# A change to a kernel

A Trainium2 kernel in Tile. Each change is traced through the code before it is run; then its result is given, and at the end why.

## The inputs

From the reference program:

~~~python
D_MODEL = 2048
BATCH = 1
SEQ = 512
DEPTH = 1
CHUNK = 64
PLE_DIM = 256
DN_HEADS = 16
DN_HEAD_DIM = 128
DN_WIDTH = DN_HEADS * DN_HEAD_DIM
SHORT_CONV = 4
CONV_CH = D_MODEL
CONV_KERNEL = 31
N_BRANCHES = 2
EPS = 1e-6
IN_SIZES = (3 * DN_WIDTH,
            DN_WIDTH,
            DN_HEADS,
            DN_HEADS,
            2 * CONV_CH,
            CONV_CH,
            N_BRANCHES * D_MODEL)
IN_COLS = sum(IN_SIZES)
kernel_name = "hybrid_gdn_conformer_streaming_block"
_drawn_inputs = setup_inputs
def setup_inputs(seed: int = 0) -> dict:
    key = jax.random.key(seed)
    ks = jax.random.split(key, 24)
    f32 = jnp.float32
    nrm = lambda k, shape, s: jax.random.normal(k, shape, f32) * s
    gain = lambda k, shape: 1.0 + 0.05 * jax.random.normal(k, shape, f32)
    dt = jnp.exp(jax.random.uniform(ks[7], (DEPTH, DN_HEADS), f32, np.log(1e-3), np.log(1e-1)))
    return {
        "x": nrm(ks[0], (BATCH, SEQ, D_MODEL), 1.0),
        "p": nrm(ks[1], (DEPTH, BATCH, SEQ, PLE_DIM), 1.0),
        "g_pre": gain(ks[2], (DEPTH, D_MODEL)),
        "w_in": nrm(ks[3], (DEPTH, D_MODEL, IN_COLS), D_MODEL ** -0.5),
        "b_gate": nrm(ks[4], (DEPTH, N_BRANCHES * D_MODEL), 0.02),
        "w_conv_qkv": nrm(ks[5], (DEPTH, SHORT_CONV, 3 * DN_WIDTH), SHORT_CONV ** -0.5),
        "a_log": jnp.log(jax.random.uniform(ks[6], (DEPTH, DN_HEADS), f32, 1.0, 16.0)),
        "dt_bias": dt + jnp.log(-jnp.expm1(-dt)),
        "g_dn_out": gain(ks[8], (DEPTH, DN_HEAD_DIM)),
        "w_dw": nrm(ks[9], (DEPTH, CONV_KERNEL, CONV_CH), CONV_KERNEL ** -0.5),
        "b_dw": nrm(ks[10], (DEPTH, CONV_CH), 0.02),
        "ln_g": gain(ks[11], (DEPTH, CONV_CH)),
        "ln_b": nrm(ks[12], (DEPTH, CONV_CH), 0.02),
        "w_br_a": nrm(ks[13], (DEPTH, DN_WIDTH, D_MODEL), DN_WIDTH ** -0.5),
        "w_br_b": nrm(ks[14], (DEPTH, CONV_CH, D_MODEL), CONV_CH ** -0.5),
        "w_out": nrm(ks[15], (DEPTH, D_MODEL, D_MODEL), D_MODEL ** -0.5),
        "g_post": gain(ks[16], (DEPTH, D_MODEL)),
        "w_ple_gate": nrm(ks[17], (DEPTH, D_MODEL, D_MODEL), D_MODEL ** -0.5),
        "w_ple_proj": nrm(ks[18], (DEPTH, PLE_DIM, D_MODEL), PLE_DIM ** -0.5),
        "g_ple": gain(ks[19], (DEPTH, D_MODEL)),
    }
def setup_inputs(seed=0):
    import zlib
    import numpy as np
    out = dict(_drawn_inputs(seed))
    spreads = {}
    factors = {'b_gate': 8.0, 'b_dw': 4.292, 'ln_g': 3.024, 'ln_b': 8.0}
    for name, (base, spread) in spreads.items():
        noise = np.random.default_rng([zlib.crc32(name.encode()), seed]).standard_normal(out[name].shape)
        drawn = base * np.exp(spread * noise) if base else spread * noise
        out[name] = __import__('jax').numpy.asarray(drawn.astype(out[name].dtype))
    for name, factor in factors.items():
        out[name] = (out[name] * factor).astype(out[name].dtype)
    return out
~~~

## The kernel

This version passes the check below. Parts that the changes do not touch are left out, as marked.

~~~python
from collections import deque
from contextlib import ExitStack
import numpy as np
import concourse.bass as bass
import concourse.tile as tile
from concourse import mybir
F32 = mybir.dt.float32
F32R = mybir.dt.float32r
AF = mybir.ActivationFunctionType
ALU = mybir.AluOpType
AX = mybir.AxisListType.X
P = 128
T = 512
NTT = T // P
D = 2048
NK = D // P
NH = 16
CHUNK = 64
EPS = 1e-6
PLE = 256
TAPS = 31
LOP = 23
HP = 4
CP = 6
QKV_TILES = 48
Z_TILE0 = 48
BA_TILE = 64
# ... lines 28 to 30 left out
V_GPRE = 0
V_CONV = V_GPRE + NK
V_DW = V_CONV + QKV_TILES * 4
V_BG = V_DW + NK * TAPS
V_BDW = V_BG + 32
V_LNG = V_BDW + NK
V_LNB = V_LNG + NK
V_GDN = V_LNB + NK
V_ALOG = V_GDN + 1
V_DT = V_ALOG + NH
V_COLS = V_DT + NH
C_ID = 0
C_SWAP = 128
C_CUM = 256
C_BLK = 384
C_HALF0 = 512
C_HALF1 = 640
C_ONES = 768
C_TRI = 896
C_VI = 960
C_COLS = 1216
# ... lines 52 to 70 left out
def _body(ctx, tc, A, out):
    nc = tc.nc
    PSUM = bass.MemoryType.PSUM
    mm = nc.tensor.matmul
    const = ctx.enter_context(tc.tile_pool(name="const", bufs=1, side="right"))
    rawp = ctx.enter_context(tc.tile_pool(name="rawp", bufs=3, side="right"))
    ring = ctx.enter_context(tc.tile_pool(name="ring", bufs=4))
    hpool = ctx.enter_context(tc.tile_pool(name="hpool", bufs=32))
    slots = ctx.enter_context(tc.tile_pool(name="slots", bufs=21, side="right"))
    small = ctx.enter_context(tc.tile_pool(name="small", bufs=2, side="right"))
    dram = ctx.enter_context(tc.tile_pool(name="dram", bufs=1, space=bass.MemoryType.DRAM))
    cst = const.tile([P, C_COLS], F32, name="cst")
    vec = const.tile([P, V_COLS], F32, name="vec")
    nc.sync.dma_start(cst[:, 0:P], A["consts"][:, 0:P])
    ident = cst[:, C_ID:C_ID + P]
    half_c = const.tile([P, 8], F32, name="half_c")
    nc.gpsimd.memset(half_c, 0.5)
    mhalf_c = const.tile([P, 8], F32, name="mhalf_c")
    nc.gpsimd.memset(mhalf_c, -0.5)
    pin = tc.keep_in_program_order
    def cc(col, n=P):
        return cst[:, col:col + n]
    def vv(col, n=1):
        return vec[:, col:col + n]
    prep_src = deque()
    prepped = deque()
    def prep():
        if not prep_src:
            return
        src = prep_src.popleft()
        raw = rawp.tile([P, 1024], F32, tag="raw", name="raw", bufs=3)
        nc.sync.dma_start(raw, src)
        for q in range(2):
            rq = raw[:, q * T:(q + 1) * T]
            w = ring.tile([P, 1024], F32R, tag="w", name="w")
# ... lines 106 to 109 left out
    def next_piece():
        while len(prepped) < 3 and prep_src:
            prep()
        return prepped.popleft()
    jobs = deque()
    active = []
    def spawn(gen, period, key=None):
        active.append([gen, period, period, key])
    def tick():
        for a in list(active):
            a[2] -= 1
            if a[2] <= 0:
                steps = next(a[0], "end")
                if steps == "end":
                    active.remove(a)
                else:
                    a[2] = steps or a[1]
    def finish(key=None):
        while any(key is None or a[3] == key for a in active):
            for a in list(active):
                if (key is None or a[3] == key) and next(a[0], "end") == "end":
                    active.remove(a)
    def run_jobs():
        while jobs:
            jobs.popleft()()
    gps_ctx = ExitStack()
    gps = gps_ctx.enter_context(tc.tile_pool(name="gps", bufs=2, space=PSUM, side="right"))
    def w_in_tile(t):
        return A["w_in"][t]
    def gemm_cm(src, rhs, evac):
        if src is not None:
            prep_src.extend([src[0], src[1]])
        def job():
            ps = gps.tile([P, T], F32, tag="g", name="g")
            for qt in range(4):
                hi, lo = next_piece()
                for kk in range(4):
                    k = qt * 4 + kk
                    rh, rl = rhs[k]
                    wh = hi[:, kk * P:(kk + 1) * P]
                    wl = lo[:, kk * P:(kk + 1) * P]
                    mm(ps, wh, rh, start=(k == 0), stop=False)
                    tick()
                    mm(ps, wh, rl, start=False, stop=False)
                    tick()
                    mm(ps, wl, rh, start=False, stop=(k == NK - 1))
                    tick()
            evac(ps)
        jobs.append(job)
    hT = []
    pe_dram = dram.tile([4, NTT, P, T], F32, name="pe_dram")
    def embed_in():
        pT = []
        for k in range(2):
            pr = slots.tile([P, T], F32, tag="s", name="pr")
            nc.sync.dma_start(pr, A["pT"][k])
            ph = slots.tile([P, T], F32R, tag="s", name="ph")
            nc.scalar.copy(ph, pr)
            pl = slots.tile([P, T], F32R, tag="s", name="pl")
            nc.vector.tensor_tensor(pl, pr, ph.bitcast(F32), ALU.subtract)
            pT.append((ph, pl))
        return pT
    def embed(j, pT, xps):
        ps = [xps.tile([P, T], F32, tag="xp", name="e_ps") for _ in range(NTT)]
# ... lines 174 to 181 left out
        for tt in range(NTT):
            e = slots.tile([P, T], F32, tag="s", name="e_sb")
# ... lines 184 to 186 left out
    def load_x():
        with tc.tile_pool(name="xin", bufs=1) as xin, tc.tile_pool(name="xps", bufs=6, space=PSUM) as xps:
            xs = []
            H = D // 2
# ... lines 191 to 194 left out
            for tt in range(NTT):
                xt = xin.tile([P, D], F32, name=f"x{tt}")
# ... lines 197 to 202 left out
                ss = small.tile([P, 2], F32, tag="xss", name="xss")
                junk = xin.tile([P, H], F32, name="xjunk")
                for hf in range(2):
                    nc.scalar.activation(junk, xt[:, hf * H:(hf + 1) * H], AF.Square, accum_out=ss[:, hf:hf + 1])
                ms = small.tile([P, 1], F32, tag="xms", name="xms")
                nc.vector.tensor_tensor(ms, ss[:, 0:1], ss[:, 1:2], ALU.add)
                nc.vector.tensor_scalar(ms, ms, 1.0 / D, EPS, ALU.mult, ALU.add)
                rs = small.tile([P, 1], F32, tag="xrs", name="xrs")
# ... lines 211 to 218 left out
            for k in range(NK):
                ps = xps.tile([P, T], F32, tag="xp", name="xp")
                for tt in range(NTT):
                    nc.tensor.transpose(ps[:, tt * P:(tt + 1) * P], xs[tt][:, k * P:(k + 1) * P], ident)
                hh = hpool.tile([P, T], F32R, tag="h", name="hh")
                hl = hpool.tile([P, T], F32R, tag="h", name="hl")
# ... lines 225 to 231 left out
    hd = heads_ctx.enter_context(tc.tile_pool(name="hd", bufs=2))
    wps = heads_ctx.enter_context(tc.tile_pool(name="wps", bufs=2, space=PSUM))
    sps = heads_ctx.enter_context(tc.tile_pool(name="sps", bufs=4, space=PSUM))
    hp1 = heads_ctx.enter_context(tc.tile_pool(name="hp1", bufs=1))
    TH = [P, NTT, NH]
    beta = hp1.tile(TH, F32, name="beta")
    neg_eg = hp1.tile(TH, F32, name="neg_eg")
    eg_sw = hp1.tile(TH, F32, name="eg_sw")
    ek = hp1.tile(TH, F32, name="ek")
    eS = hp1.tile([P, 2, NTT, NH], F32, name="eS")
    e_dram = dram.tile([NH // 2, P, 512], F32, name="e_dram")
    u_dram = dram.tile([NK, P, T], F32, name="u_dram")
    Tc = hp1.tile([P, 8, 64], F32, name="Tc")
    nc.gpsimd.memset(Tc, 0.0)
    VP = hp1.tile([P, 8, 2, 64], F32, name="VP")
    nc.gpsimd.memset(VP, 0.0)
    Xz = [[hp1.tile([P, P], F32, name=f"Xz{i}{par}") for par in range(2)] for i in range(2)]
    vz = [[hp1.tile([P, P], F32, name=f"vz{i}{par}") for par in range(2)] for i in range(2)]
# ... lines 250 to 253 left out
    def beta_decay(ps):
        sb = hd.tile([32, T], F32, tag="cv", name="ba_cm")
        nc.scalar.copy(sb, ps[0:32, :])
        yield
        pt = wps.tile([P, T], F32, tag="w", name="ba_t")
# ... lines 259 to 264 left out
        scratch = [slots.tile([P, 8, n], F32, tag="s", name="ba_s") for _ in range(2)]
        taken = [0]
        def tl(nm):
            taken[0] += 1
            return scratch[(taken[0] - 1) // 8][:, (taken[0] - 1) % 8, :]
# ... lines 270 to 276 left out
        ea = hp1.tile([P, NH], F32, name="ea")
# ... lines 278 to 298 left out
        g = hp1.tile(TH, F32, name="g_log")
# ... lines 300 to 303 left out
        pc = wps.tile([P, T], F32, tag="w", name="gc_ps")
# ... lines 305 to 309 left out
        gc = hp1.tile(TH, F32, name="gc")
# ... lines 311 to 321 left out
        pw = wps.tile([P, T], F32, tag="w", name="sw_ps")
        mm(pw[:, 0:n], cc(C_SWAP), eg, start=True, stop=True)
        nc.vector.tensor_copy(eg_sw.rearrange("p t h -> p (t h)"), pw[:, 0:n])
        blk = hp1.tile([P, P], F32R, name="blk")
        nc.vector.tensor_copy(blk, cc(C_BLK))
        gh = hp1.tile(TH, F32R, name="gh")
        nc.vector.tensor_copy(gh, g)
        gl = hp1.tile(TH, F32R, name="gl")
        nc.vector.tensor_tensor(gl, g, gh.bitcast(F32), ALU.subtract)
        tri = cst[:, C_TRI:C_TRI + 64].unsqueeze(1).unsqueeze(1).broadcast_to([P, 2, NTT, 64])
        for gi in range(NH // 2):
            tg = []
            for eng, src, tag in ((nc.vector, gh, "ke"), (nc.gpsimd, gl, "vh")):
                t = hd.tile([P, 2, NTT, 64], F32R, tag=tag, name="tg", bufs=2)
# ... lines 336 to 340 left out
            pr = wps.tile([P, T], F32, tag="w", name="r_ps")
# ... lines 342 to 344 left out
            ed = hd.tile([P, 2, NTT, 64], F32, tag="W", name="E_mk", bufs=1)
# ... lines 346 to 356 left out
    def conv4(ps, ct):
        y = hd.tile([P, T], F32, tag="cv", name="cv")
        w0 = V_CONV + ct * 4
        nc.scalar.activation(y, ps, AF.Copy, scale=vv(w0 + 3))
        for s in range(1, 4):
            nc.vector.scalar_tensor_tensor(y[:, s:], ps[:, 0:T - s], vv(w0 + 3 - s), y[:, s:], ALU.mult, ALU.add)
        return y
    hstate = [dict() for _ in range(NH)]
    def evac_k(h):
        def f(ps):
            y = conv4(ps, 16 + h)
            kc = hd.tile([P, T], F32, tag="kc", name="kc", bufs=2)
            nc.scalar.activation(kc, y, AF.Silu)
            kq = hd.tile([P, NTT, 4, 64], F32, tag="kq", name="kq", bufs=4)
            nc.gpsimd.tensor_copy(kq[:, :, 0::3, :], kc.rearrange("p (t x i) -> p t x i", x=2, i=64))
            hstate[h].update(kc=kc, kq=kq)
        return f
    def evac_q(h):
        def f(ps):
            y = conv4(ps, h)
            nc.scalar.activation(hstate[h]["kq"][:, :, 1:3, :], y.rearrange("p (t x i) -> p t x i", x=2, i=64), AF.Silu)
        return f
    def evac_v(h):
        def f(ps):
            y = conv4(ps, 32 + h)
            vc = hd.tile([P, T], F32, tag="vc", name="vc", bufs=2)
            nc.scalar.activation(vc, y, AF.Silu)
            hstate[h].update(vc=vc)
        return f
    def evac_z(h):
        def f(ps):
            z = hd.tile([P, T], F32, tag="za", name="za", bufs=3)
            nc.scalar.activation(z, ps, AF.Silu)
            hstate[h].update(z=z)
        return f
    def head_scan(g, hh, G):
# ... lines 393 to 396 left out
        O = hd.tile([P, NTT, P], F32, tag="O", name="O", bufs=2)
        S = None
        for c in range(8):
# ... lines 400 to 405 left out
            else:
                pa = sps.tile([P, P], F32, tag="s", name="psA")
# ... lines 408 to 412 left out
            pb = sps.tile([P, P], F32, tag="s", name="psB")
            mm(pb, VP[:, x, :, :].rearrange("p x i -> p (x i)"), X, start=True, stop=True)
            yield
            if c < 7:
                nc.scalar.activation(vt[a:a + 64, :], pb[a:a + 64, :], AF.Copy, scale=c_all[a:a + 64, x:x + 1])
                yield 2
                pS = sps.tile([P, P], F32, tag="s", name="psS")
                mm(pS, ke[:, tt, :], vt, start=True, stop=True)
                S2 = hd.tile([P, P], F32, tag="S", name="S", bufs=4)
# ... lines 422 to 425 left out
                S = S2
# ... lines 427 to 431 left out
        ms = hd.tile([P, NTT], F32, tag="ms", name="ms")
        junk = hd.tile([P, P], F32, tag="junk", name="junk", bufs=1)
# ... lines 434 to 436 left out
        rs = hd.tile([P, NTT], F32, tag="ors", name="ors")
        nc.vector.scalar_tensor_tensor(rs, ms, 1.0 / P, G["epsq"][:, hh * NTT:(hh + 1) * NTT], ALU.mult, ALU.add)
        rs2 = hd.tile([P, NTT], F32, tag="ors2", name="ors2")
# ... lines 440 to 446 left out
        po = wps.tile([P, NTT, 2, 64], F32, tag="w", name="po")
# ... lines 448 to 452 left out
        oa = slots.tile([P, T], F32, tag="s", name="oa")
# ... lines 454 to 458 left out
    def group(g):
        G = dict(ke=[], vh=[])
        E = hd.tile([P, 2, NTT, 64], F32, tag="E", name="E", bufs=1)
        nc.sync.dma_start(E.rearrange("p h t i -> p (h t i)"), e_dram[g])
        sk = hd.tile([P, 8], F32, tag="sk", name="sk")
        sq = hd.tile([P, 8], F32, tag="sq", name="sq")
        nk = hd.tile([P, 8], F32, tag="nk", name="nk")
        c_all = hd.tile([P, 8], F32, tag="c_all", name="c_all")
        W = hd.tile([P, 8, 2, 64], F32, tag="W", name="W", bufs=1)
        Ec = E.rearrange("p h t i -> p (h t) i")
        junk = hd.tile([P, P], F32, tag="junk", name="junk", bufs=1)
# ... lines 470 to 473 left out
        for hh, h, s4, kq, kc, vc in heads:
            pk = wps.tile([P, NTT, P], F32, tag="w", name="pk")
# ... lines 476 to 480 left out
            ke = hd.tile([P, NTT, P], F32, tag="ke", name="ke", bufs=2)
# ... lines 482 to 485 left out
            rk = hd.tile([P, NTT], F32, tag="rk", name="rk")
            nc.vector.reciprocal(rk, sk[:, s4])
            nc.vector.tensor_tensor(c_all[:, s4], rk, beta[:, :, h], ALU.mult)
            nc.gpsimd.tensor_tensor(Ec[:, s4, :], E[:, hh], c_all[:, s4].unsqueeze(2).broadcast_to([P, NTT, 64]), ALU.mult)
        for hh, h, s4, kq, kc, vc in heads:
            yield
            pq = wps.tile([P, NTT, P], F32, tag="w", name="pq")
# ... lines 493 to 497 left out
        for hh, h, s4, kq, kc, vc in heads:
            pv = wps.tile([P, NTT, P], F32, tag="w", name="pv")
# ... lines 500 to 502 left out
            vh = hd.tile([P, NTT, P], F32, tag="vh", name="vh", bufs=2)
            nc.vector.tensor_tensor(vh, pv, nk[:, s4].unsqueeze(2).broadcast_to([P, NTT, P]), ALU.mult)
            G["vh"].append(vh)
        yield
        pgs = []
        for hh, h, s4, kq, kc, vc in heads:
            pg = wps.tile([P, NTT, 2, 64], F32, tag="w", name="pg")
            for c in range(8):
                tt, par = divmod(c, 2)
                a = 64 * par
                pair = kq[:, tt, 0:2, :] if par == 0 else kq[:, tt, 3:1:-1, :]
                mm(pg[a:a + 64, tt, :, :], kq[:, tt, 3 * par, :], pair, start=True, stop=True)
            pgs.append(pg)
        yield 6
        for hh, h, s4, kq, kc, vc in heads:
            nc.vector.scalar_tensor_tensor(W[:, s4, 0, :], pgs[hh][:, :, 0, :], -1.0, Ec[:, s4, :], ALU.mult, ALU.mult)
            nc.vector.tensor_tensor(W[:, s4, 1, :], pgs[hh][:, :, 1, :], Ec[:, s4, :], ALU.mult)
        pe = wps.tile([P, T], F32, tag="w", name="pe")
        mm(pe[:, 0:8], cc(C_SWAP), sq, start=True, stop=True)
        epsq = hd.tile([P, 8], F32, tag="epsq", name="epsq")
        nc.vector.tensor_scalar(epsq, pe[:, 0:8], EPS, EPS * P, ALU.add, ALU.mult)
        G.update(epsq=epsq, c=c_all)
        U = W[:, :, 0, :]
        QK = W[:, :, 1, :]
        Ud = hd.tile([P, 32, 4, 8], F32, tag="Ud", name="Ud", bufs=1)
        for qd in range(4):
            r = slice(32 * qd, 32 * qd + 32)
            b = 32 * (qd % 2)
            nc.scalar.copy(Ud[r], U[r, :, b:b + 32].rearrange("p x s -> p s x").unsqueeze(2).broadcast_to([32, 32, 4, 8]))
        yield
        VT = hd.tile([P, 32, 8], F32, tag="VT", name="VT", bufs=1)
        nc.gpsimd.tensor_copy(VT.rearrange("p j i -> p (j i)"), cc(C_VI, 256))
        UT = hd.tile([P, 32, 32], F32, tag="UT", name="UT", bufs=1)
        UTf = UT.rearrange("p m j -> p (m j)")
# ... lines 537 to 539 left out
        prod = hd.tile([P, 256], F32, tag="prod", name="prod", bufs=1)
# ... lines 541 to 554 left out
        Vd = hd.tile([P, 8, 4, 8], F32, tag="Vd", name="Vd", bufs=1)
        nc.vector.transpose(Vd.rearrange("p i r x -> p (i r x)"), VT.rearrange("p j i -> p i j"))
        yield
        for qd in (0, 2, 1, 3):
            r = slice(32 * qd, 32 * qd + 32)
            b, par = 32 * (qd % 2), qd // 2
            dst = VP[r, :, par, b:b + 32]
# ... lines 562 to 564 left out
        pz = wps.tile([P, 8, 64], F32, tag="w", name="pz")
        py = wps.tile([P, 8, 32], F32, tag="w", name="py")
        for x in range(8):
            for a in (0, 64):
                mm(py[a + 32:a + 64, x, :], U[a:a + 32, x, 32:64], Tc[a:a + 32, x, 0:32], start=True, stop=True)
        for x in range(8):
            for a in (0, 64):
                mm(pz[a:a + 64, x, :], Tc[a:a + 64, x, :], QK[a:a + 64, x, :], start=True, stop=True)
        yield 6
        Y = hd.tile([P, 8, 32], F32, tag="Y", name="Y", bufs=1)
        for a in (0, 64):
            nc.scalar.copy(Y[a + 32:a + 64], py[a + 32:a + 64])
        for par in range(2):
            r = slice(64 * par, 64 * par + 64)
            nc.scalar.copy(VP[r, :, 1 - par, :], pz[r])
        yield 8
        pd = wps.tile([P, 8, 2, 32], F32, tag="w", name="pd")
        for x in range(8):
            for a in (0, 64):
                mm(pd[a:a + 32, x], Y[a + 32:a + 64, x, :], VP[a + 32:a + 64, x, :, 32:64], start=True, stop=True)
        yield 6
        for par in range(2):
            r = slice(64 * par, 64 * par + 32)
            nc.scalar.copy(VP[r, :, par, 32:64], pd[r, :, par, :])
            v = VP[r, :, 1 - par, 32:64]
            nc.vector.tensor_tensor(v, v, pd[r, :, 1 - par, :], ALU.add)
        yield
        scans = [head_scan(g, hh, G) for hh in range(2)]
        while scans:
            wait = None
            for s in list(scans):
                got = next(s, "end")
                if got == "end":
                    scans.remove(s)
                else:
                    wait = got
            yield wait
    for g in range(NH // 2):
        pair = (2 * g, 2 * g + 1)
        for h in pair:
            gemm_cm(w_in_tile(16 + h), hT, evac_k(h))
            gemm_cm(w_in_tile(h), hT, evac_q(h))
            gemm_cm(w_in_tile(32 + h), hT, evac_v(h))
        jobs.append(lambda g=g: spawn(group(g), HP, "heads"))
        for h in pair:
            gemm_cm(w_in_tile(Z_TILE0 + h), hT, evac_z(h))
    u_t = [None] * NK
    done = [0]
    acc = []
    sg_t = {}
    cpool = [slots, "s"]
    def evac_glu_b(i):
        def f(ps):
            sg = cpool[0].tile([P, T], F32, tag=cpool[1], name="sg")
            nc.scalar.activation(sg, ps, AF.Sigmoid)
            sg_t[i] = sg
        return f
    def dwconv(i, u):
        w0 = V_DW + i * TAPS
        y = cpool[0].tile([P, T], F32, tag=cpool[1], name="uc")
# ... lines 625 to 629 left out
        if i == 0:
            acc.append(slots.tile([P, T], F32, tag="s", name="acc"))
            nc.gpsimd.tensor_copy(acc[0], y)
        else:
            nc.gpsimd.tensor_tensor(acc[0], acc[0], y, ALU.add)
        nc.sync.dma_start(u_dram[i], y)
        done[0] += 1
    def evac_glu_a(i):
        def f(ps):
            u = sg_t.pop(i)
            nc.vector.tensor_tensor(u, ps, u, ALU.mult)
            spawn(dwconv(i, u), CP)
        return f
    def glu_pair(i):
        gemm_cm(w_in_tile(GLU_TILE0 + 16 + i), hT, evac_glu_b(i))
        gemm_cm(w_in_tile(GLU_TILE0 + i), hT, evac_glu_a(i))
    mixed = [None] * NK
    gate_b = [None] * NK
    def evac_gate(dst, i, col, pool=None):
        def f(ps):
            gt = (pool or slots).tile([P, T], F32, tag="s2" if pool else "s", name="gt")
            nc.scalar.activation(gt, ps, AF.Sigmoid, bias=vv(V_BG + col))
            dst[i] = gt
        return f
    def gate_a(i):
        gemm_cm(w_in_tile(GATE_TILE0 + i), hT, evac_gate(mixed, i, i))
# ... lines 656 to 662 left out
    lop = s2_ctx.enter_context(tc.tile_pool(name="lop", bufs=LOP))
    s2 = s2_ctx.enter_context(tc.tile_pool(name="s2", bufs=40 - LOP))
    cpool[:] = [s2, "s2"]
    def low(n, name, dt=F32R):
        return lop.tile([P, T], dt, tag="lop", name=name) if n < LOP else s2.tile([P, T], dt, tag="s2", name=name)
    oT = []
    def split_oa():
        for h in range(NH):
            oh = low(2 * h, "oh")
            nc.scalar.copy(oh, o_a[h])
            ol = low(2 * h + 1, "ol")
            nc.vector.tensor_tensor(ol, o_a[h], oh.bitcast(F32), ALU.subtract)
            oT.append((oh, ol))
            yield
    spawn(split_oa(), 7, "oa")
    def evac_ya(i):
        def f(ps):
            nc.vector.tensor_tensor(mixed[i], ps, mixed[i], ALU.mult)
        return f
    gate_a(4)
    glu_pair(1)
    jobs.append(lambda: finish("oa"))
    nglu = 2
    for i in range(NK):
        gemm_cm(A["w_br_a"][i], oT, evac_ya(i))
        if i + 5 < NK:
# ... lines 689 to 695 left out
    def layer_norm():
        while done[0] < NK:
            yield
        for i in range(NK):
            u_t[i] = s2.tile([P, T], F32, tag="s2", name="ur")
            nc.sync.dma_start(u_t[i], u_dram[i])
            yield
        pm = lps.tile([P, T], F32, tag="l", name="mean_ps")
        mm(pm, ones, acc[0], start=True, stop=True)
        mean = low(0, "mean", F32)
        nc.vector.tensor_scalar(mean, pm, 1.0 / D, None, ALU.mult)
        acc2 = low(0, "acc2", F32)
        for i in range(NK):
            u = u_t[i]
            (nc.gpsimd if i % 3 == 2 else nc.vector).tensor_tensor(u, u, mean, ALU.subtract)
            sq = low(0, "lsq", F32) if i else acc2
            nc.scalar.activation(sq, u, AF.Square)
            if i:
                (nc.vector if i % 2 else nc.gpsimd).tensor_tensor(acc2, acc2, sq, ALU.add)
            yield
        yield
        pvr = lps.tile([P, T], F32, tag="l", name="var_ps")
        for tt in range(NTT):
            mm(pvr[:, tt:tt + 1], acc2[:, tt * P:(tt + 1) * P], ones[:, 0:1], start=True, stop=True)
        yield
        var = lnp.tile([P, NTT], F32, name="var")
        nc.vector.tensor_scalar(var, pvr[:, 0:NTT], 1.0 / D, EPS, ALU.mult, ALU.add)
        rst = lnp.tile([P, NTT], F32, name="rst")
        nc.gpsimd.tensor_tensor(rst, var, mhalf_c[:, 0:NTT], ALU.pow)
        dg = low(0, "dg", F32)
        for tt in range(NTT):
# ... lines 727 to 729 left out
        prs = lps.tile([P, T], F32, tag="l", name="rstd_ps")
        mm(prs, ones, dg, start=True, stop=True)
        rstd = low(0, "rstd", F32)
        nc.scalar.copy(rstd, prs)
        yield
        for i in range(NK):
# ... lines 736 to 738 left out
            yield
            while zb[i] is None:
                yield
            nc.vector.tensor_tensor(u, u, zb[i], ALU.mult)
            uh = low(0, "uh")
            nc.scalar.copy(uh, u)
            ul = low(LOP if i < 33 - LOP else 0, "ul")
            nc.vector.tensor_tensor(ul, u, uh.bitcast(F32), ALU.subtract)
            uT[i] = (uh, ul)
            yield
    def evac_zb(i):
        def f(ps):
            z = low(0, "zb", F32)
            nc.scalar.activation(z, ps, AF.Silu)
            zb[i] = z
        return f
    jobs.append(lambda: spawn(layer_norm(), 10))
    for i in range(NK):
        gemm_cm(w_in_tile(ZB_TILE0 + i), hT, evac_zb(i))
    mixT = [None] * NK
    def evac_yb(i):
        def f(ps):
            gt = gate_b[i]
            nc.vector.tensor_tensor(gt, ps, gt, ALU.mult)
            m = mixed[i]
            nc.vector.tensor_tensor(m, m, gt, ALU.add)
            added.add(i)
        return f
    added = set()
    AW = {n: [None] * 4 for n in ("A11", "S1", "S2", "S3", "S4")}
    CC = [None] * 8
    Sf = {}
    LO, HI = slice(0, 256), slice(256, 512)
    def sw_split(pool, tag, src):
        hi = pool.tile([P, T], F32R, tag=tag, name="oph")
        nc.scalar.copy(hi, src)
        lo = pool.tile([P, T], F32R, tag=tag, name="opl")
        nc.vector.tensor_tensor(lo, src, hi.bitcast(F32), ALU.subtract)
        return hi, lo
    def halves(k2):
        for n in range(2):
            yield 2 * k2 + n, slice(n * 256, n * 256 + 256)
    def combine(k2):
        ah = hpool.tile([P, T], F32R, tag="h", name="ah")
        al = hpool.tile([P, T], F32R, tag="h", name="al")
        s1 = slots.tile([P, T], F32, tag="s", name="sf")
        for kk, c in halves(k2):
            while not (kk in added and kk + 8 in added):
                yield
            nc.vector.tensor_tensor(s1[:, c], mixed[kk][:, HI], mixed[kk + 8][:, HI], ALU.subtract)
            nc.scalar.copy(ah[:, c], mixed[kk][:, LO])
            nc.vector.tensor_tensor(al[:, c], mixed[kk][:, LO], ah[:, c].bitcast(F32), ALU.subtract)
            yield
        AW["A11"][k2] = (ah, al)
        AW["S1"][k2] = sw_split(hpool, "h", s1)
        yield
        s3_ = slots.tile([P, T], F32, tag="s", name="sf")
        s4 = slots.tile([P, T], F32, tag="s", name="sf")
        for kk, c in halves(k2):
            nc.vector.tensor_tensor(s3_[:, c], mixed[kk][:, LO], mixed[kk][:, HI], ALU.subtract)
            nc.vector.tensor_tensor(s1[:, c], s1[:, c], mixed[kk][:, LO], ALU.subtract)
        yield
        for kk, c in halves(k2):
            nc.vector.tensor_tensor(s4[:, c], mixed[kk + 8][:, LO], s1[:, c], ALU.add)
        AW["S2"][k2] = sw_split(slots, "s", s1)
        yield
        AW["S4"][k2] = sw_split(slots, "s", s4)
        Sf[k2] = s3_
        yield
# ... lines 808 to 810 left out
    def split_mixed():
        for k2 in range(4):
            yield from combine(k2)
    def split_s3():
        for k2 in range(4):
            AW["S3"][k2] = sw_split(s3, "s3", Sf.pop(k2))
            yield
    order = [k + 8 * n for k in range(8) for n in range(2)]
    AHEAD = 5
    def gate_b_tile(i, pool):
        gemm_cm(w_in_tile(GATE_TILE0 + 16 + i), hT, evac_gate(gate_b, i, 16 + i, pool))
    gate_b_tile(order[0], None)
    gate_b_tile(order[1], None)
    jobs.append(finish)
    for n in range(2, AHEAD):
        gate_b_tile(order[n], s2)
    for n, i in enumerate(order):
        if n + AHEAD < NK:
            gate_b_tile(order[n + AHEAD], s2)
        elif n + AHEAD == NK:
            jobs.append(lambda: spawn(mix, 6, "mix"))
        gemm_cm(A["w_br_b"][i], uT, evac_yb(i))
    mix = split_mixed()
    lnp_ctx = ExitStack()
    lnp = lnp_ctx.enter_context(tc.tile_pool(name="lnp", bufs=1))
    lps = lnp_ctx.enter_context(tc.tile_pool(name="lps", bufs=2, space=PSUM))
# ... lines 837 to 840 left out
    s3 = ctx.enter_context(tc.tile_pool(name="s3", bufs=20))
    fps = ctx.enter_context(tc.tile_pool(name="fps", bufs=8, space=PSUM))
    fsm = ctx.enter_context(tc.tile_pool(name="fsm", bufs=1))
    LOW, HIGH, ALL = (0, 1), (2, 3), (0, 1, 2, 3)
    SLOT, HP_, S3_ = (slots, "s"), (hpool, "h"), (s3, "s3")
    def unit(home, name, dt=F32):
        return home[0].tile([P, T], dt, tag=home[1], name=name)
    def bcast_row(src, j, home=S3_):
        t = unit(home, "grow")
        nc.scalar.dma_start(t, src[:, j * T:(j + 1) * T].broadcast_to([P, T]))
        return t
    def inv_rms(ss, tag):
        n = ss.shape[1]
        tot = fsm.tile([P, n], F32, name="tot" + tag)
        nc.vector.tensor_reduce(tot, ss, AX, ALU.add)
        nc.vector.tensor_scalar(tot, tot, 1.0 / D, EPS, ALU.mult, ALU.add)
        r = fsm.tile([P, n], F32, name="rms" + tag)
        nc.gpsimd.tensor_tensor(r, tot, mhalf_c[:, 0:n], ALU.pow)
        return r
    WO = A["w_out"]
    B11, B12, B22, B21 = range(4)
    entries = deque()
    sources = deque()
    pieces = deque()
    tb = {}
    count = [0]
    def load(jp, blk, q):
        loads[0] += 1
        if early[0] or loads[0] % 4:
            raw = rawp.tile([P, 1024], F32, tag="raw", name="raw", bufs=3)
        else:
            raw = s3.tile([P, 1024], F32, tag="rw", name="rw", bufs=1)
        nc.sync.dma_start(raw, WO[jp, blk, q])
        return raw
    early = [True]
    loads = [0]
    def acc(t, jp, blk, q):
        nc.gpsimd.dma_start(t, WO[jp, blk, q], accum_op=ALU.add)
    def e_a(jp, q):
        early[0] = jp == 0
        b11 = load(jp, B11, q)
        b12 = load(jp, B12, q)
        early[0] = False
        t = tb[q] = s3.tile([P, 1024], F32, tag="t", name="t", bufs=4)
        nc.vector.tensor_tensor(t, b11, b12, ALU.add)
        return [b11, t]
    def e_63(jp, q):
        acc(tb[q], jp, B22, q)
        return [tb[q], load(jp, B22, q)]
    def sum_t3(jp, q, b22):
        b12 = load(jp, B12, q)
        nc.vector.tensor_tensor(b12, b12, b22, ALU.add)
        return b12
    def e_b(jp, q):
        acc(tb[q], jp, B22, q)
        b22 = load(jp, B22, q)
        return [tb[q], sum_t3(jp, q, b22), b22]
    def e_p7(jp, q):
        return [sum_t3(jp, q, load(jp, B22, q))]
    def e_p2(jp, q):
        acc(tb[q], jp, B21, q)
        return [load(jp, B21, q)]
    def e_t(jp, q):
        return [tb[q]]
    def e_c(jp, q):
        return e_p2(jp, q) + [tb[q]]
    def split_piece():
        src = sources.popleft()
        n = count[0]
        count[0] += 1
        two = []
        for m in range(2):
            if n < 8:
                two.append(ring.tile([P, 1024], F32R, tag="w", name="wsp") if n % 3 < 2 else
                           s3.tile([P, 1024], F32R, tag="wx", name="wsp", bufs=5))
            elif n % 2 == 0:
                two.append(ring.tile([P, 1024], F32R, tag="w", name="wsp"))
            else:
                two.append(s3.tile([P, 1024], F32R, tag="wx", name="wsp", bufs=5))
        hi, lo = two
        nc.scalar.copy(hi, src)
        nc.vector.tensor_tensor(lo, src, hi.bitcast(F32), ALU.subtract)
        pieces.append((hi, lo))
    def next_piece_sw():
        ahead = 3 if count[0] < 10 else 4
        while len(pieces) < ahead and (sources or entries):
            while len(sources) < 2 and entries:
                sources.extend(entries.popleft()())
            split_piece()
        return pieces.popleft()
    OPND = {"P1": "A11", "Q5": "S1", "P7": "S3", "P6": "S2", "P3": "S4", "P2": "A12", "Q4": "A22"}
    def stage(entry, jp):
        for q in range(4):
            entries.append(lambda q=q: entry(jp, q))
    def mms(ps, pr, piece, q, t):
        wh, wl = piece
        for n in range(2):
            kk = 2 * q + n
            c = slice(n * T, n * T + T)
            lh, ll = mix_opnd(OPND[pr], kk, t)
            mm(ps, lh, wh[:, c], start=kk == 0, stop=False)
            mm(ps, lh, wl[:, c], start=False, stop=False)
            mm(ps, ll, wh[:, c], start=False, stop=kk == 7)
    def bank():
        return fps.tile([P, T], F32, tag="f", name="f")
    def run(products, side=None):
        ps = {}
        for q in range(4):
            for pr in products:
                piece = next_piece_sw()
                if q == 0:
                    ps[pr] = [bank() for _ in range(2)]
                for t in range(2):
                    mms(ps[pr][t], pr, piece, q, t)
                if side:
                    side()
        return ps
    def snap(home, ps):
        t = unit(home, "snap")
        nc.scalar.copy(t, ps)
        return t
    def add(dst, a, b):
        nc.vector.tensor_tensor(dst, a, b, ALU.add)
        return dst
    def minus(dst, a, b):
        nc.vector.tensor_tensor(dst, a, b, ALU.subtract)
        return dst
    x1 = [[None] * 4 for _ in range(NTT)]
    x1T = {}
    ssm = fsm.tile([P, NTT, 4], F32, name="ssm")
    ssp = fsm.tile([P, NTT, 5], F32, name="ssp")
    def rows(t, tt, j):
        return t[tt * P:(tt + 1) * P, j * T:(j + 1) * T]
    def out_fin(jp, gp):
        def f(tt, n, c):
            j = 2 * jp + n
            junk = unit(S3_, "fjunk")
            nc.scalar.activation(junk, c, AF.Square, accum_out=ssm[:, tt, j:j + 1])
            nc.vector.tensor_tensor(c, c, gp[n], ALU.mult)
            x1[tt][j] = c
        return f
    def mix_opnd(name, kk, t):
        if name in ("A12", "A22"):
            c = (256 if name == "A22" else 0) + t * P
            return [x[:, c:c + P] for x in CC[kk]]
        c = (kk % 2) * 256 + t * P
        return [x[:, c:c + P] for x in AW[name][kk // 2]]
    def x1_lhs(k, tt):
        b = (k % 2) * 256 + (tt % 2) * P
        return [t[:, b:b + P] for t in x1T[k // 2, tt // 2]]
    def load_x_again(tts, home):
        xr = {}
        for j in range(4):
            for tt in tts:
                xr[tt, j] = unit(home, "xr")
                nc.sync.dma_start(xr[tt, j], rows(A["x"], tt, j))
        return xr
    def post(tts, xr):
        rm = inv_rms(ssm[:, tts[0]:tts[0] + 2, :], f"m{tts[0]}")
        for j in range(4):
# ... lines 1001 to 1003 left out
            for k2 in (2 * j, 2 * j + 1):
                ps = fps.tile([P, T], F32, tag="f", name="x1t")
                for n in range(4):
                    k = 2 * k2 + n // 2
                    nc.tensor.transpose(ps[:, n * P:(n + 1) * P], x1[tts[n % 2]][j][:, (k % 4) * P:(k % 4 + 1) * P], ident)
                xh = unit(HP_, "xh", F32R)
                nc.scalar.copy(xh, ps)
                xl = unit(HP_, "xl", F32R)
                nc.vector.tensor_tensor(xl, ps, xh.bitcast(F32), ALU.subtract)
                x1T[k2, tts[0] // 2] = (xh, xl)
                yield
    def stepper(gen, n=1):
        def f(k=None):
            for _ in range(n):
                next(gen, None)
        return f
    def drain(gen):
        for _ in gen:
            pass
    for e, jp in ((e_a, 0), (e_b, 0), (e_c, 0), (e_a, 1), (e_63, 1), (e_p2, 1), (e_p7, 1), (e_t, 1)):
        stage(e, jp)
    def opening():
        yield from mix
        yield from split_s3()
    gen = opening()
    ps = run(("P1", "Q5"), stepper(gen, 2))
    drain(gen)
    s1 = [snap(S3_, x) for x in ps["P1"]]
    s5 = [snap(S3_, x) for x in ps["Q5"]]
    gp = [bcast_row(A["g_post"], j) for j in (0, 1)]
    fin = out_fin(0, gp)
    ps = run(("P6", "P7", "P3"))
    u2 = [add(unit(S3_, "u2"), ps["P6"][t], s1[t]) for t in range(2)]
    d = [minus(unit(S3_, "d"), s5[t], u2[t]) for t in range(2)]
    u3 = [add(u2[t], ps["P7"][t], u2[t]) for t in range(2)]
    for t in range(2):
        fin(t, 1, add(d[t], ps["P3"][t], d[t]))
        fin(2 + t, 1, minus(s5[t], s5[t], u3[t]))
    ps = run(("P2", "Q4"))
    for t in range(2):
        fin(t, 0, add(s1[t], ps["P2"][t], s1[t]))
    for t in range(2):
        fin(2 + t, 0, add(u3[t], ps["Q4"][t], u3[t]))
    ps = run(("P1", "Q5"))
    s1 = [snap(SLOT, x) for x in ps["P1"]]
    s5 = [snap(SLOT, x) for x in ps["Q5"]]
    gp = [bcast_row(A["g_post"], j) for j in (2, 3)]
    fin = out_fin(1, gp)
    xr = load_x_again(LOW, HP_)
    ps = run(("P6", "P3"))
    u2 = [add(unit(SLOT, "u2"), ps["P6"][t], s1[t]) for t in range(2)]
    for t in range(2):
        d = minus(unit(SLOT, "d"), s5[t], u2[t])
        fin(t, 1, add(d, ps["P3"][t], d))
    ps = run(("P2",))
    for t in range(2):
        fin(t, 0, add(s1[t], ps["P2"][t], s1[t]))
    pgen = post(LOW, xr)
    ps = run(("P7",), stepper(pgen))
    u3 = [add(u2[t], ps["P7"][t], u2[t]) for t in range(2)]
    for t in range(2):
        fin(2 + t, 1, minus(s5[t], s5[t], u3[t]))
    xr = load_x_again(HIGH, SLOT)
    prep_src.extend(A["w_ple_gate"][j, kp] for j in (0, 0, 1, 2) for kp in range(8))
    ps = run(("Q4",), stepper(pgen, 3))
    drain(pgen)
    for t in range(2):
        fin(2 + t, 0, add(u3[t], ps["Q4"][t], u3[t]))
    def gemm_tm(lhs, evac, tts=ALL, side=None):
        ps = {tt: bank() for tt in tts}
        for k in range(NK):
# ... lines 1075 to 1077 left out
            for tt in tts:
                lh, ll = lhs(k, tt)
                mm(ps[tt], lh, wh, start=k == 0, stop=False)
                mm(ps[tt], lh, wl, start=False, stop=False)
                mm(ps[tt], ll, wh, start=False, stop=k == NK - 1)
        for tt in tts:
            evac(tt, ps[tt])
    e_t4 = [[None] * 4 for _ in range(NTT)]
    def load_e(j):
        for tt in range(NTT):
            e_t4[tt][j] = unit(S3_ if j < 2 else SLOT, "e")
            nc.sync.dma_start(e_t4[tt][j], pe_dram[j, tt])
    held = []
    hold_raw = {}
    def hold(k):
        if k % 2 == 0:
            hold_raw[0] = rawp.tile([P, 1024], F32, tag="raw", name="raw", bufs=3)
            nc.sync.dma_start(hold_raw[0], A["w_ple_gate"][3, k // 2])
        rq = hold_raw[0][:, (k % 2) * T:(k % 2 + 1) * T]
        if k < 14:
            pool, tag, bufs = (s3, "t", 4) if k < 4 else (s3, "rw", 1) if k < 5 else (s3, "wx", 5) if k < 10 else (ring, "w", 4)
            w = pool.tile([P, 1024], F32R, tag=tag, name="wh", bufs=bufs)
            hi, lo = w[:, 0:T], w[:, T:]
        else:
            home = S3_ if k == 14 else SLOT
            hi, lo = unit(home, "hih", F32R), unit(home, "loh", F32R)
        nc.scalar.copy(hi, rq)
        nc.vector.tensor_tensor(lo, rq, hi.bitcast(F32), ALU.subtract)
        held.append((hi, lo))
    def ple_last(gp):
        def f(tt, ps):
            e = e_t4[tt][3]
            sg = slots.tile([P, T], F32, tag="s", name="fsg")
            for h in range(2):
                c = slice(h * 256, h * 256 + 256)
                nc.scalar.activation(sg[:, c], ps[:, c], AF.Sigmoid)
                nc.vector.tensor_tensor(e[:, c], sg[:, c], e[:, c], ALU.mult)
                junk = slots.tile([P, T], F32, tag="s", name="fjunk")
                nc.scalar.activation(junk[:, c], e[:, c], AF.Square, accum_out=ssp[:, tt, 3 + h:4 + h])
            nc.vector.tensor_tensor(sg, e, gp, ALU.mult)
            e_t4[tt][3] = sg
        return f
    def ple_evac(j, gp):
        def f(tt, ps):
            sg = slots.tile([P, T], F32, tag="s", name="fsg")
            nc.scalar.activation(sg, ps, AF.Sigmoid)
            s = e_t4[tt][j]
            nc.vector.tensor_tensor(s, sg, s, ALU.mult)
            junk = slots.tile([P, T], F32, tag="s", name="fjunk")
            nc.scalar.activation(junk, s, AF.Square, accum_out=ssp[:, tt, j:j + 1])
            nc.vector.tensor_tensor(s, s, gp, ALU.mult)
        return f
    gp = bcast_row(A["g_ple"], 0)
    load_e(0)
    pgen = post(HIGH, xr)
    gemm_tm(x1_lhs, ple_evac(0, gp), LOW, stepper(pgen))
    for _ in pgen:
        pass
# ... lines 1136 to 1139 left out
    load_e(3)
    gemm_tm(x1_lhs, ple_evac(2, bcast_row(A["g_ple"], 2)), ALL, lambda k: hold(k) if k < 12 else None)
    last = ple_last(bcast_row(A["g_ple"], 3))
    for k in range(12, NK):
        hold(k)
    for tt in range(NTT):
        ps = fps.tile([P, T], F32, tag="f", name="f")
        for k in range(NK):
            wh, wl = held[k]
            lh, ll = x1_lhs(k, tt)
            mm(ps, lh, wh, start=k == 0, stop=False)
            mm(ps, lh, wl, start=False, stop=False)
            mm(ps, ll, wh, start=False, stop=k == NK - 1)
        last(tt, ps)
        rp = inv_rms(ssp[:, tt:tt + 1, :], f"p{tt}")
        for j in range(4):
            s = e_t4[tt][j]
            nc.vector.scalar_tensor_tensor(s, s, rp, x1[tt][j], ALU.mult, ALU.add)
            nc.sync.dma_start(out[tt * P:(tt + 1) * P, j * T:(j + 1) * T], s)
def _cm_tiles(w, cols):
    t = np.stack([w[:, c:c + P] for c in cols])
    return np.ascontiguousarray(t.reshape(len(cols), 2, 8, P, P).transpose(0, 1, 3, 2, 4).reshape(len(cols), 2, P, 8 * P))
def _tm_tiles(w):
    k = w.shape[0] // (2 * P)
    return np.ascontiguousarray(w.reshape(k, 2, P, 4, T).transpose(3, 0, 2, 1, 4).reshape(4, k, P, 2 * T))
def _sw_tiles(w):
    t = w.reshape(2, 4, 2, P, 2, 2, T).transpose(4, 0, 5, 1, 3, 2, 6)
    t = np.stack([t[:, 0, 0], t[:, 0, 1], t[:, 1, 1], t[:, 1, 0]], axis=1)
    return np.ascontiguousarray(t.reshape(2, 4, 4, P, 2 * T))
def _cols(v):
    return v.reshape(-1, P).T
def kernel(**inputs):
    import concourse.bacc as _bacc
    from concourse.bass_utils import run_bass_kernel_spmd as _run
    a = {k: np.asarray(v)[0] for k, v in inputs.items()}
    w_in = a["w_in"]
# ... lines 1176 to 1182 left out
    arrays = {
# ... lines 1184 to 1189 left out
        "w_br_b": _cm_tiles(a["w_br_b"], [c * P for c in range(NK)]),
        "w_out": _sw_tiles(a["w_out"]),
        "w_ple_gate": _tm_tiles(a["w_ple_gate"]),
        "w_ple_proj": _tm_tiles(a["w_ple_proj"])[:, 0],
        "g_post": np.ascontiguousarray(a["g_post"].reshape(1, D)),
        "g_ple": np.ascontiguousarray(a["g_ple"].reshape(1, D)),
    }
    nc = _bacc.Bacc("TRN2", target_bir_lowering=False, num_devices=1, dynamic_dma_scratch_size=1024)
    feed, aps = {}, {}
    for name, arr in arrays.items():
        arr = np.ascontiguousarray(arr)
        feed[f"in_{name}"] = arr
        aps[name] = nc.dram_tensor(f"in_{name}", arr.shape, mybir.dt.from_np(arr.dtype), kind="ExternalInput").ap()
    out = nc.dram_tensor("out_0_dram", (T, D), F32, kind="ExternalOutput").ap()
# ... lines 1204 to 1209 left out
~~~

## The check

Each version is built for the chip and then run in the instruction-level simulator with its race detector on. The run must end, and the outputs must be finite and agree with the reference within bounds. A version can fail by a data race, a semaphore race, a deadlock, NaN or inf, wrong values, a read of memory that it has not written, or a refusal by the build. The simulator fills memory that was never written with NaN and refuses most reads of bytes that still belong to an earlier tile. Tile gives a tile its slot at its first write; tiles of one tag take their slots in the order in which the code first writes them, while other ready work may be reordered; a deadlock over slots is found when the kernel is built.

## Change 1, to the kernel above

~~~diff
--- before.py
+++ after.py
@@ -679,9 +679,40 @@
         def f(ps):
             nc.vector.tensor_tensor(mixed[i], ps, mixed[i], ALU.mult)
         return f
+    WO = A["w_out"]
+    B11, B12, B22, B21 = range(4)
+    T1, T2, T3, T4 = range(4)
+    sums = dram.tile([2, 4, 4, P, 1024], F32, name="wo_sums")
+    def presum():
+        for jp in range(2):
+            for q in range(4):
+                cs = [slice(n * T, n * T + T) for n in range(2)]
+                a = [slots.tile([P, T], F32, tag="s", name="wsum") for n in range(2)]
+                def take(t, blk, add):
+                    for n in range(2):
+                        nc.gpsimd.dma_start(t[n], WO[jp, blk, q][:, cs[n]], **(dict(accum_op=ALU.add) if add else {}))
+                        yield
+                def give(t, m):
+                    for n in range(2):
+                        nc.gpsimd.dma_start(sums[jp, m, q][:, cs[n]], t[n])
+                        yield
+                yield from take(a, B11, False)
+                b = [slots.tile([P, T], F32, tag="s", name="wsum") for n in range(2)]
+                yield from take(b, B12, False)
+                yield from take(a, B12, True)
+                yield from take(b, B22, True)
+                yield from give(a, T1)
+                yield from give(b, T3)
+                yield from take(a, B22, True)
+                yield 24
+                yield from give(a, T2)
+                yield from take(a, B21, True)
+                yield 24
+                yield from give(a, T4)
     gate_a(4)
     glu_pair(1)
     jobs.append(lambda: finish("oa"))
+    jobs.append(lambda: spawn(presum(), 10, "presum"))
     nglu = 2
     for i in range(NK):
         gemm_cm(A["w_br_a"][i], oT, evac_ya(i))
@@ -857,53 +888,24 @@
         r = fsm.tile([P, n], F32, name="rms" + tag)
         nc.gpsimd.tensor_tensor(r, tot, mhalf_c[:, 0:n], ALU.pow)
         return r
-    WO = A["w_out"]
-    B11, B12, B22, B21 = range(4)
+    OPND = {"P1": "A11", "Q5": "S1", "P7": "S3", "P6": "S2", "P3": "S4", "P2": "A12", "Q4": "A22"}
+    WHICH = {"P1": (WO, B11), "P2": (WO, B21), "P3": (WO, B22),
+             "Q5": (sums, T1), "P6": (sums, T2), "P7": (sums, T3), "Q4": (sums, T4)}
     entries = deque()
     sources = deque()
     pieces = deque()
-    tb = {}
     count = [0]
-    def load(jp, blk, q):
+    loads = [0]
+    def load(jp, pr, q):
+        n = loads[0]
         loads[0] += 1
-        if early[0] or loads[0] % 4:
+        if n < 3 or n % 8 in (1, 4, 7):
             raw = rawp.tile([P, 1024], F32, tag="raw", name="raw", bufs=3)
         else:
-            raw = s3.tile([P, 1024], F32, tag="rw", name="rw", bufs=1)
-        nc.sync.dma_start(raw, WO[jp, blk, q])
-        return raw
-    early = [True]
-    loads = [0]
-    def acc(t, jp, blk, q):
-        nc.gpsimd.dma_start(t, WO[jp, blk, q], accum_op=ALU.add)
-    def e_a(jp, q):
-        early[0] = jp == 0
-        b11 = load(jp, B11, q)
-        b12 = load(jp, B12, q)
-        early[0] = False
-        t = tb[q] = s3.tile([P, 1024], F32, tag="t", name="t", bufs=4)
-        nc.vector.tensor_tensor(t, b11, b12, ALU.add)
-        return [b11, t]
-    def e_63(jp, q):
-        acc(tb[q], jp, B22, q)
-        return [tb[q], load(jp, B22, q)]
-    def sum_t3(jp, q, b22):
-        b12 = load(jp, B12, q)
-        nc.vector.tensor_tensor(b12, b12, b22, ALU.add)
-        return b12
-    def e_b(jp, q):
-        acc(tb[q], jp, B22, q)
-        b22 = load(jp, B22, q)
-        return [tb[q], sum_t3(jp, q, b22), b22]
-    def e_p7(jp, q):
-        return [sum_t3(jp, q, load(jp, B22, q))]
-    def e_p2(jp, q):
-        acc(tb[q], jp, B21, q)
-        return [load(jp, B21, q)]
-    def e_t(jp, q):
-        return [tb[q]]
-    def e_c(jp, q):
-        return e_p2(jp, q) + [tb[q]]
+            raw = s3.tile([P, 1024], F32, tag="rw", name="rw", bufs=5)
+        src, blk = WHICH[pr]
+        nc.sync.dma_start(raw, src[jp, blk, q])
+        sources.append(raw)
     def split_piece():
         src = sources.popleft()
         n = count[0]
@@ -922,16 +924,13 @@
         nc.vector.tensor_tensor(lo, src, hi.bitcast(F32), ALU.subtract)
         pieces.append((hi, lo))
     def next_piece_sw():
-        ahead = 3 if count[0] < 10 else 4
-        while len(pieces) < ahead and (sources or entries):
-            while len(sources) < 2 and entries:
-                sources.extend(entries.popleft()())
+        while len(sources) < 5 and entries:
+            load(*entries.popleft())
+        while len(pieces) < (3 if count[0] < 10 else 4) and sources:
             split_piece()
+            if entries:
+                load(*entries.popleft())
         return pieces.popleft()
-    OPND = {"P1": "A11", "Q5": "S1", "P7": "S3", "P6": "S2", "P3": "S4", "P2": "A12", "Q4": "A22"}
-    def stage(entry, jp):
-        for q in range(4):
-            entries.append(lambda q=q: entry(jp, q))
     def mms(ps, pr, piece, q, t):
         wh, wl = piece
         for n in range(2):
@@ -1020,41 +1019,48 @@
     def drain(gen):
         for _ in gen:
             pass
-    for e, jp in ((e_a, 0), (e_b, 0), (e_c, 0), (e_a, 1), (e_63, 1), (e_p2, 1), (e_p7, 1), (e_t, 1)):
-        stage(e, jp)
+    for jp, prs in ((0, ("P1", "P2", "Q5", "P6", "P3", "P7", "Q4")), (1, ("P1", "Q5", "P6", "P3", "P2", "P7", "Q4"))):
+        entries.extend((jp, pr, q) for pr in prs for q in range(4))
     def opening():
         yield from mix
         yield from split_s3()
     gen = opening()
-    ps = run(("P1", "Q5"), stepper(gen, 2))
+    ps = run(("P1",), stepper(gen, 4))
     drain(gen)
     s1 = [snap(S3_, x) for x in ps["P1"]]
-    s5 = [snap(S3_, x) for x in ps["Q5"]]
     gp = [bcast_row(A["g_post"], j) for j in (0, 1)]
     fin = out_fin(0, gp)
-    ps = run(("P6", "P7", "P3"))
-    u2 = [add(unit(S3_, "u2"), ps["P6"][t], s1[t]) for t in range(2)]
+    ps = run(("P2",))
+    for t in range(2):
+        fin(t, 0, add(unit(S3_, "c11"), ps["P2"][t], s1[t]))
+    ps = run(("Q5",))
+    s5 = [snap(S3_, x) for x in ps["Q5"]]
+    ps = run(("P6",))
+    u2 = [add(s1[t], ps["P6"][t], s1[t]) for t in range(2)]
     d = [minus(unit(S3_, "d"), s5[t], u2[t]) for t in range(2)]
+    ps = run(("P3",))
+    for t in range(2):
+        fin(t, 1, add(d[t], ps["P3"][t], d[t]))
+    ps = run(("P7",))
     u3 = [add(u2[t], ps["P7"][t], u2[t]) for t in range(2)]
     for t in range(2):
-        fin(t, 1, add(d[t], ps["P3"][t], d[t]))
         fin(2 + t, 1, minus(s5[t], s5[t], u3[t]))
-    ps = run(("P2", "Q4"))
-    for t in range(2):
-        fin(t, 0, add(s1[t], ps["P2"][t], s1[t]))
+    ps = run(("Q4",))
     for t in range(2):
         fin(2 + t, 0, add(u3[t], ps["Q4"][t], u3[t]))
-    ps = run(("P1", "Q5"))
+    ps = run(("P1",))
     s1 = [snap(SLOT, x) for x in ps["P1"]]
-    s5 = [snap(SLOT, x) for x in ps["Q5"]]
     gp = [bcast_row(A["g_post"], j) for j in (2, 3)]
     fin = out_fin(1, gp)
+    ps = run(("Q5",))
+    s5 = [snap(SLOT, x) for x in ps["Q5"]]
     xr = load_x_again(LOW, HP_)
-    ps = run(("P6", "P3"))
+    ps = run(("P6",))
     u2 = [add(unit(SLOT, "u2"), ps["P6"][t], s1[t]) for t in range(2)]
+    d = [minus(unit(S3_, "d"), s5[t], u2[t]) for t in range(2)]
+    ps = run(("P3",))
     for t in range(2):
-        d = minus(unit(SLOT, "d"), s5[t], u2[t])
-        fin(t, 1, add(d, ps["P3"][t], d))
+        fin(t, 1, add(d[t], ps["P3"][t], d[t]))
     ps = run(("P2",))
     for t in range(2):
         fin(t, 0, add(s1[t], ps["P2"][t], s1[t]))
@@ -1095,7 +1101,7 @@
             nc.sync.dma_start(hold_raw[0], A["w_ple_gate"][3, k // 2])
         rq = hold_raw[0][:, (k % 2) * T:(k % 2 + 1) * T]
         if k < 14:
-            pool, tag, bufs = (s3, "t", 4) if k < 4 else (s3, "rw", 1) if k < 5 else (s3, "wx", 5) if k < 10 else (ring, "w", 4)
+            pool, tag, bufs = (s3, "rw", 5) if k < 5 else (s3, "wx", 5) if k < 10 else (ring, "w", 4)
             w = pool.tile([P, 1024], F32R, tag=tag, name="wh", bufs=bufs)
             hi, lo = w[:, 0:T], w[:, T:]
         else:
~~~

### Trace

1. The hunks, in order.
   - `presum` generator: DRAM tile `sums` [2,4,4,P,1024], two pairs of `slots` tiles (tag "s", 21 slots), gpsimd DMAs, some accumulating. It is spawned after `finish("oa")`.
   - `WHICH`, `load`: raw tiles go to `rawp` "raw" (3) or `s3` "rw" (now 5). Tag "t" (4) goes away.
   - `next_piece_sw`: up to 5 sources, then a load after each split.
   - `entries`: tuples (jp, product, q).
   - Product order: one product per `run`. The first now steps `gen` by 4. New `c11` in `S3_`; u2 of jp=0 goes into s1.
   - jp=1: `d` moves from `SLOT` to `S3_`, both tiles made before P3.
   - `hold`: k<5 uses "rw".

2. `presum` values. a = B11, then += B12, stored as T1. b = B12 + B22, stored as T3. a += B22 gives T2, and += B21 gives T4. The old code gave Q5 B11+B12, P6 that plus B22, P7 B12+B22, and Q4 the T2 sum plus B21. `WHICH` names the same blocks. Products P1, P2 and P3 read B11, B21 and B22 as before.

3. Can an accumulate lose data beside another access? The Trainium skill's DMA page says an accumulate reads its destination and writes later, and that the earlier DMA's semaphore must be waited for. Each touch of `a[n]` (write, accumulate, store, accumulate) overlaps the earlier one on a tracked tile, so a wait is generated. Closed. The accumulates are issued by gpsimd, the legal issuer. The DRAM tile `sums` is also tracked, which orders the later sync loads after the stores.

4. Do `slots` overflow in that phase? One (jp,q) trip is 20 yields of 10 ticks plus 2 of 24, or 248. Eight trips take about 1984 ticks. A gemm is 48 ticks; 16 `w_br_a` jobs plus the remaining gates and GLUs, about 55 in all if the hidden lines queue them, give about 2640. Live at worst: mixed 16, acc 1, presum 4 = 21 of 21. The two `gate_b` tiles come after the generator has ended. A new `a` waits for an older `give`, already issued. Closed on these counts.

5. The load ring. n = 0,1,2 go to raw, 3 to rw, 4 to raw. Load 4 needs raw slot 0, freed by split 0, which is written after it. Is that a cycle? Split 0 runs on scalar and vector into `ring`, needs only load 0, and may be taken ahead. No cycle. Middle: load 7 needs raw 1, split before it; load 12 needs raw 4. rw: load 11 needs rw 3, and split 6 precedes load 11. Last: `entries` empties and only splits remain. Sound.

6. Operands of the new order. P1 piece q needs `AW["A11"][q]`. Formerly two pieces of 2 steps passed per q; now one piece of 4, the same 4, 8 and 12 steps. `drain(gen)` precedes P2, so A12 exists provided `combine` makes it; its last lines are left out. Banks: two per product of eight. Formulas: c11 = P2+s1, u2 = P6+s1 in place after P2 read s1, d = s5-u2, u3 = u2+P7. All agree with the old ones.

7. Bytes of `s3`: before, t 4, rw 1, wx 5 at 4 KiB; now rw 5, wx 5. Equal. The "s3" tag keeps 20 slots of 2 KiB.

8. Count tag "s3" in jp=0. S3 operands 8, s1 2, gp 2, c11 2, s5 2, d 2 = 18, plus a `fjunk` or two. At the end: 8 operands, x1 8 (c11, d, s5, u3), gp 2 = 18. Fits.

9. Count it in jp=1. Operands 8 (until the second P7), x1 8, new gp 2, `d` 2 = 20. `fin(t, 1, ...)` then asks for `fjunk`, the 21st. Is that fatal? A slot returns when P7 q=0 has read `AW["S3"][0]`. Those matmuls need splits, loads and banks, none dependent on `fjunk`; P3's banks are freed by `add(d[t], ...)`, which precedes the activation. Ready work may pass the blocked activation. This is a stall rather than a printed cycle.

10. Follow `d` further. `x1[tt][j] = c` makes the two `d` tiles x1[0][3] and x1[1][3]. The last loop reads them in `nc.vector.scalar_tensor_tensor(s, s, rp, x1[tt][j], ...)`. Could `post` replace them with xr tiles? Its three lines are left out, but x1T takes 8 iterations of 2 tiles for each half, 32 in all, the whole of `hpool` (32), and all are read by `x1_lhs` to the end. The LOW xr tiles are in `hpool` too, so they cannot outlive `post`; the LOW results stay in x1's tiles. The same function serves HIGH.

11. Count "s3" at the last phase.
    - x1 of j=0,1: 8 tiles.
    - `d`: 2 tiles, new here.
    - `load_e` with `S3_ if j < 2`: 4 + 4 = 8. `ple_evac` writes into the same tile and the final loop stores it.
    - `bcast_row(A["g_ple"], 3)` with default `home=S3_`: 1, read by `last` for every tt.
    - `hold(14)`: `home = S3_ if k == 14`, hi and lo: 2.
    The sum is 8+2+8+1+2 = 21 against `bufs=20`. Before, `d` lay in `slots` and the sum was 19.

12. Can one return before `lo` of k=14 is written? The row tile is written before `hold(14)`, so it holds its slot. x1 and e tiles of tt=0 are released by tt=0's output, which needs `last(0, ps)`, which needs 16 k-steps including `held[14]`. The later tt are behind the same pair. `grow` 0 to 2 and all junk are already excluded. So `loh` waits for a slot freed only by work that reads `loh`. Reordering cannot break this, since first writes of one tag keep code order.

13. `hold` in "rw": five tiles k=0..4 on five slots, whose loads have all been split. Same number of 4 KiB tiles as before. No fault.

14. Weighing: the values, waits and bytes of the presums hold, and the jp=1 peak of step 9 may be only a stall. The slot cycle of steps 11 and 12 holds on every schedule and would be met at build time, before any simulation. The forecast is a deadlock over tag "s3", reliant only on `post` keeping its results in x1's tiles.

Verdict before the run: it deadlocks (chance of passing: 6 in 100).

### Result

The version deadlocked.

~~~text
DeadlockException: Deadlock detected!
Tile loh_20094 (needed by I-20096, InstTensorTensor from kernel.py::1111) is waiting for a slot of tag 's3' of pool 's3' (bufs=20); all of that tag's slots are held by c11_17917, c11_17922, d_18081, d_18083, d_18587, d_18589, e_18996, e_18998, e_19000, e_19002, e_19445, e_19447, e_19449, e_19451, grow_20081, hih_20093, snap_17829, snap_17831, snap_18001, snap_18003.
If the tiles on a line above must be live at the same time, raise bufs= for their tag or give some of them another tag.
  line 1210, in kernel: with tile.TileContext(nc) as tc:
~~~

## Trying a fix

Steps 10 to 12 found this: `loh_20094` is the 21st tile of tag "s3". The message's 20 holders include `d_18587` and `d_18589`, the second-half pair. Returning that pair to `SLOT`, its former home, clears both this peak and step 9's, and keeps the new product order.

~~~diff
--- before.py
+++ after.py
@@ -1058,5 +1058,5 @@
     ps = run(("P6",))
     u2 = [add(unit(SLOT, "u2"), ps["P6"][t], s1[t]) for t in range(2)]
-    d = [minus(unit(S3_, "d"), s5[t], u2[t]) for t in range(2)]
+    d = [minus(unit(SLOT, "d"), s5[t], u2[t]) for t in range(2)]
     ps = run(("P3",))
     for t in range(2):
~~~

The last phase then keeps 8+8+1+2 = 19 tiles in "s3" of 20. In `slots`, the second P6 has freed S2's eight, so S4's 8 with s1, s5, u2 and d make 16 of 21. At the end 8 results, 8 e tiles and `hold(15)`'s 2 make 18, leaving three for `fsg` and junk. The remaining risk is a race or a wrong value in the presums, which the build's refusal kept from being simulated. Chance of passing: 87 in 100.

The patched version passed the check.

The run confirms the one-line patch: the build ends, and the simulation finds no race, semaphore race or wrong value, though the patched version was not run on a chip. It cures the fault. Both `d` tiles are still made before P3, and the presums, load ring and product order stay; only the move of `d` to "s3" is given up. The forecast's end count takes the HIGH `xr` tiles as released, which rests on left-out lines of `post`. Its count of 16 in `slots` takes the tiles of `CC` to lie in another pool, which rests on the left-out end of `combine`.

## Why change 1 failed

The deciding rule is the check's own: a tile gets its slot at its first write, and tiles of one tag are first written in code order. So no reordering helps when every holder of a full tag is released only by work that needs the tile still waiting.

Before the change, the second pass built its `d` tiles in `SLOT`. That choice kept these long-lived results out of "s3" and left one slot spare.

On a chip. The build stops while the instructions are being ordered, so no program exists and nothing reaches a chip.

The trace in hindsight. The forecast was right. Steps 10 to 12 decided it and hold: the alias through `x1[tt][j] = c`, the sum of 21, and the release chain through `held[14]`.

Step 4 rested on left-out job lines ("if the hidden lines queue them"), step 6 on the unseen end of `combine`, step 10 on unseen lines of `post`, and step 11 on an unprinted `load_e(1)`. The message confirms the x1 holders and all eight e tiles. The build reached `loh`, so the `fjunk` wait of step 9 did not stop it. The patched version keeps the presums and the load ring of steps 2 to 5, and it passed.

To carry over. When a change moves a tile to another pool tag, follow its aliases (here `x1[tt][j] = c`) to the last reader and recount that tag at its fullest later phase, where holders may be released only by work that needs the tile still waiting.
